# A change to a kernel

A Trainium2 kernel in raw Bass. Each change is traced through the code before it is run; then its result is given, and at the end why.

## The inputs

From the reference program:

~~~python
D_MODEL = 1024
BATCH = 1
SEQ = 512
DEPTH = 1
MEM_LEN = 256
ATT_HEADS = 16
ATT_KV_HEADS = 4
ATT_HEAD_DIM = 64
WINDOW = 128
HG_HEADS = 8
HG_DK = 128
HG_DV = D_MODEL // HG_HEADS
HG_CHUNK = 64
X_HEADS = 4
X_HEAD_DIM = D_MODEL // X_HEADS
N_GROUPS = 4
EXPERTS_PER_GROUP = 8
N_EXPERTS = N_GROUPS * EXPERTS_PER_GROUP
TOP_K = 2
EXPERT_FF = 512
EPS = 1e-6
NEG_BIG = -1e30
F_FLOOR = 1e-30
ATT_Q = ATT_HEADS * ATT_HEAD_DIM
ATT_KV = ATT_KV_HEADS * ATT_HEAD_DIM
HG_K = HG_HEADS * HG_DK
HG_V = HG_HEADS * HG_DV
IN_WIDTHS = (ATT_Q, ATT_KV, ATT_KV, HG_K, HG_K, HG_V, HG_V, D_MODEL, D_MODEL)
P_IN = ATT_Q + 2 * ATT_KV + 2 * HG_K + 2 * HG_V + 2 * D_MODEL
kernel_name = "hybrid_swa_sink_hgrn2_gated_merge_hier_moe"
_drawn_inputs = setup_inputs
def setup_inputs(seed: int = 0) -> dict:
    key = jax.random.key(seed)
    ks = jax.random.split(key, 20)
    n = jax.random.normal
    D = D_MODEL
    return {
        "x": n(ks[0], (BATCH, SEQ, D), jnp.float32),
        "mem": n(ks[1], (BATCH, MEM_LEN, D), jnp.float32),
        "mix_norm": 1.0 + 0.05 * n(ks[2], (DEPTH, D), jnp.float32),
        "w_in": n(ks[3], (DEPTH, D, P_IN), jnp.float32) * D ** -0.5,
        "b_in": 0.02 * n(ks[4], (DEPTH, P_IN), jnp.float32),
        "attn_sinks": 0.5 * n(ks[5], (DEPTH, ATT_HEADS), jnp.float32),
        "hg_lb_logits": 0.5 * n(ks[6], (DEPTH, HG_K), jnp.float32),
        "hg_out_norm": 1.0 + 0.05 * n(ks[7], (DEPTH, HG_DV), jnp.float32),
        "w_out": n(ks[8], (DEPTH, D, D), jnp.float32) * D ** -0.5,
        "cross_norm": 1.0 + 0.05 * n(ks[9], (DEPTH, D), jnp.float32),
        "mem_norm": 1.0 + 0.05 * n(ks[10], (D,), jnp.float32),
        "w_cq": n(ks[11], (DEPTH, D, D), jnp.float32) * D ** -0.5,
        "w_ckv": n(ks[12], (DEPTH, D, 2 * D), jnp.float32) * D ** -0.5,
        "w_co": n(ks[13], (DEPTH, D, D), jnp.float32) * D ** -0.5,
        "ffn_norm": 1.0 + 0.05 * n(ks[14], (DEPTH, D), jnp.float32),
        "w_router": n(ks[15], (DEPTH, D, N_GROUPS + N_EXPERTS), jnp.float32) * D ** -0.5,
        "b_router": 0.01 * n(ks[16], (DEPTH, N_GROUPS + N_EXPERTS), jnp.float32),
        "w_gate_up": n(ks[17], (DEPTH, N_EXPERTS, D, 2 * EXPERT_FF), jnp.float32) * D ** -0.5,
        "w_down": n(ks[18], (DEPTH, N_EXPERTS, EXPERT_FF, D), jnp.float32) * EXPERT_FF ** -0.5,
        "final_norm": 1.0 + 0.05 * n(ks[19], (D,), jnp.float32),
    }
def setup_inputs(seed=0):
    import zlib
    import numpy as np
    out = dict(_drawn_inputs(seed))
    spreads = {}
    factors = {'attn_sinks': 8.0,
     'cross_norm': 3.005,
     'mem_norm': 2.872,
     'ffn_norm': 2.717,
     'b_router': 6.891}
    for name, (base, spread) in spreads.items():
        noise = np.random.default_rng([zlib.crc32(name.encode()), seed]).standard_normal(out[name].shape)
        drawn = base * np.exp(spread * noise) if base else spread * noise
        out[name] = __import__('jax').numpy.asarray(drawn.astype(out[name].dtype))
    for name, factor in factors.items():
        out[name] = (out[name] * factor).astype(out[name].dtype)
    return out
~~~

## The kernel

This version passes the check below. Parts that the changes do not touch are left out, as marked.

~~~python
import numpy as np
import concourse.bass as bass
from concourse import mybir
from concourse.alu_op_type import AluOpType as ALU
from contextlib import ExitStack
F32 = mybir.dt.float32
BF16 = mybir.dt.bfloat16
I32 = mybir.dt.int32
U32 = mybir.dt.uint32
ACT = mybir.ActivationFunctionType
AX = mybir.AxisListType
P = 128
SEQ, D, MEM = 512, 1024, 256
NT, MT, KC = SEQ // P, MEM // P, D // P
HEADS, KVH, HD = 16, 4, 64
# ... lines 16 to 23 left out
SLOTS = 64
NB = 7
WB = 3
LEVELS = 7
# ... lines 28 to 32 left out
PAIR_AT = (0, 7, 15)
ITEMS = 22
VALUE_AT = 14
HALF_K, HALF_T = KC // 2, SEQ // 2
class Steps:
    def __init__(self, eng, sem, turn=0, per=0):
        self.eng, self.sem, self.base, self.per, self.n = eng, sem, turn * per, per, 0
    def did(self, ins):
        self.n += 1
        ins.then_inc(self.sem, 1)
    def sync(self):
        self.eng.wait_ge(self.sem, self.base + self.n)
    def link(self, ins):
        self.did(ins)
# ... lines 47 to 49 left out
class Order:
    def __init__(self, eng):
        self.eng, self.last = eng, None
    def ended(self, sem, value):
        self.last = (sem, value)
    def wait(self):
        if self.last:
            self.eng.wait_ge(*self.last)
            self.last = None
def build_kernel(nc, x, mem, mix_norm, w_in, b_in, attn_sinks, hg_lb_logits, hg_out_norm, w_out, cross_norm,
                 mem_norm, w_cq, w_ckv, w_co, ffn_norm, w_router, b_router, w_gate_up, w_down, final_norm, out):
    with ExitStack() as whole:
        def sb(name, shape, dt=F32, ctx=whole):
            return ctx.enter_context(nc.sbuf_tensor(name, shape, dt))
        psum = [whole.enter_context(nc.psum_tensor(f"bank{i}", [P, 512], F32)) for i in range(8)]
# ... lines 65 to 70 left out
        pass_first = sb("pass_first", [P, NT, SEQ // SLOTS - 1])
# ... lines 72 to 77 left out
        mix = x_rows[:].rearrange("p t d -> p (t d)").rearrange("p (j t) -> p j t", t=SEQ)
# ... lines 79 to 91 left out
        ring_landed = [whole.enter_context(nc.semaphore(f"ring_landed{q}")) for q in range(4)]
        mem_home, k_home = (nc.dram_tensor(n, (P, KC, MEM), F32, kind="Internal").ap() for n in ("mem_home", "k_home"))
        x_home = nc.dram_tensor("x_home", (P, NT, D), F32, kind="Internal").ap()
        x_away = whole.enter_context(nc.semaphore("x_away"))
        y_dram = nc.dram_tensor("expert_out", ((NE - LATE) * SLOTS, D), F32, kind="Internal").ap()
        x_kept = nc.dram_tensor("x_kept", (P, KC, SEQ), F32, kind="Internal").ap()
# ... lines 98 to 104 stand in the diff
        flat_0 = [w[:].rearrange("p k f -> p (k f)") for w in weights_0]
        slot_at = [flat_0[n // 4][:, n % 4 * D:(n % 4 + 1) * D].rearrange("p (k f) -> p k f", f=P) for n in range(NB)]
        i_bias = flat_0[1][:, 3 * D:4 * D]
        k_dup = flat_0[2][:, 0:KVH * SEQ].rearrange("p (h t) -> p h t", t=SEQ)
        v_kv = flat_0[2][:, KVH * SEQ:KVH * SEQ + NT * KVH * HD].rearrange("p (n f) -> p n f", n=NT)
        chunk_keep, state_keys = (flat_0[2][:, n:n + SEQ] for n in (3 * D, 3 * D + SEQ))
        win_landed = [front_scope.enter_context(nc.semaphore(f"win_landed{i}")) for i in range(NB)]
        setup_phase(nc, psum, locals())
        mixer_phase(nc, psum, locals())
        front_scope.close()
# ... lines 115 to 126 left out
def columns(w, n, first=0):
    return w[0].rearrange("(k p) f -> p k f", p=P)[:, :, first + n * P:first + (n + 1) * P]
def token_quarters(h):
    return [[h[:, a * HALF_K:(a + 1) * HALF_K, b * HALF_T:(b + 1) * HALF_T] for b in range(2)] for a in range(2)]
def setup_phase(nc, psum, v):
    g = v
    with ExitStack() as ctx:
        def sb(name, shape, dt=F32):
            return ctx.enter_context(nc.sbuf_tensor(name, shape, dt))
        def sem(name):
            return ctx.enter_context(nc.semaphore(name))
        x_t = sb("x_first", [P, KC, SEQ])
# ... lines 139 to 144 left out
        rstd = sb("rstd", [P, SEQ])
# ... lines 146 to 155 left out
        const, cols_tr, x_spilled = sem("const"), sem("cols_transposed"), sem("x_spilled")
        tr_x, tr_mem, x_got, mem_got = sem("tr_x"), sem("tr_mem"), sem("x_got"), sem("mem_got")
        squared, rooted, spread, spread_mm = sem("squared"), sem("rooted"), sem("diag_set"), sem("rstd_spread")
        lb_exp, steps, h_done, h_summed = sem("lb_exp"), sem("setup_steps"), sem("h_mix_set"), sem("h_summed")
        mm_done, evac = sem("block_mm"), sem("block_read")
        ident, ones = g["ident"], g["ones"]
        mem_cols, x_cols = slice(0, MT), slice(MT, MT + NT)
        block = ctx.enter_context(nc.Block())
# ... lines 164 to 198 left out
        def _(act):
# ... lines 200 to 205 left out
            def root(rows, n, cols, before):
                for t in range(n):
# ... lines 208 to 210 left out
                    act.activation(squares[:], rows[:, t], ACT.Square, scale=D ** -0.5,
# ... lines 212 to 222 left out
            for k in range(KC):
                act.wait_ge(tr_x, k + 1)
                act.activation(x_t[:, k], psum[4 + k % 2][:], ACT.Copy).then_inc(x_got, 1)
        @block.gpsimd
        def _(pool):
            st = Steps(pool, const)
            for t, c in ((ident, 0.0), (ones, 1.0), (g["mean_d"], 1.0 / D), (g["eps"], EPS), (g["tri"], 1.0),
                         (g["swa_mask"], 0.0), (g["level_mask"], 1.0), (g["chunk_keep"], 1.0)):
                st.did(pool.memset(t[:] if t is not g["chunk_keep"] else t, c))
            st.sync()
            st.did(pool.affine_select(out=ident[:], in_=ident[:], compare_op=ALU.not_equal, fill=1.0, base=0,
                                      pattern=[[-1, P]], channel_multiplier=1))
            st.did(pool.affine_select(out=g["tri"][:], in_=g["tri"][:], compare_op=ALU.is_gt, fill=0.0, base=0,
                                      pattern=[[1, P]], channel_multiplier=-1))
            m = g["swa_mask"]
            st.did(pool.affine_select(out=m[:], in_=m[:], compare_op=ALU.is_ge, fill=NEG, base=P,
                                      pattern=[[-1, 2 * P]], channel_multiplier=1))
            st.sync()
            st.did(pool.affine_select(out=m[:], in_=m[:], compare_op=ALU.is_gt, fill=NEG, base=0,
                                      pattern=[[1, 2 * P]], channel_multiplier=-1))
            st.did(pool.memset(g["mean_v"][:], 1.0 / P))
            ck = g["chunk_keep"]
            st.did(pool.memset(ck[:, :].rearrange("p (c t) -> p c t", t=P)[:, :, 0:1], 0.0))
            st.did(pool.iota(g["slot_row"][:], [[1, SLOTS]], base=0, channel_multiplier=0,
# ... lines 247 to 260 stand in the diff
            pool.tensor_tensor(t_1, quarter[0][1], quarter[0][0], ALU.subtract).then_inc(h_summed, 1)
            pool.tensor_tensor(t_3, quarter[1][1], quarter[0][1], ALU.subtract).then_inc(h_summed, 1)
            pool.wait_ge(h_summed, 1)
            pool.tensor_tensor(t_2, quarter[1][1], t_1, ALU.subtract).then_inc(h_summed, 1)
            pool.wait_ge(h_summed, 3)
            pool.tensor_tensor(t_4, quarter[1][0], t_2, ALU.subtract).then_inc(h_summed, 1)
# ... lines 267 to 322 left out
        def _(dve):
# ... lines 324 to 327 left out
            def root(tiles, cols, first):
                dve.wait_ge(rooted, 2 if first == 0 else 4)
                newton(dve, st, r[:, cols], a[:, cols], ss[:, cols], g["eps"][:, 0:1])
                for t in range(tiles):
                    last = dve.tensor_scalar(diag[:, t], ident[:], r[:, first + t:first + t + 1], None, ALU.mult)
                last.then_inc(spread, 1)
# ... lines 334 to 347 left out
            for c, col in enumerate((C_FH, C_QH, C_OG, C_GA, C_GH)):
                st.did(dve.tensor_scalar(pk[:, :, c], b[:, col // P:col // P + NJ], -1.0, None, ALU.mult))
            for c, col in enumerate((C_QH, C_QA, C_OG)):
                st.did(dve.tensor_copy(pk[:, :, 5 + c], b[:, col // P:col // P + NJ]))
            st.did(dve.tensor_copy(pk[:, :, 8], lb[:]))
            st.did(dve.tensor_scalar(pk[:, :, 9], lb[:], -1.0, 1.0, ALU.mult, ALU.add))
            dve.wait_ge(wide_landed, 16 * len(wide_loads))
            st.did(dve.tensor_copy(pk[:, :, 10:12], sinks[:].rearrange("p (j u) -> p j u", u=2)))
# ... lines 356 to 369 left out
            for q in range(2):
                n = KC + q
                dve.wait_ge(mm_done, n + 1)
                for u in range(2):
                    src = slice(u * HD, (u + 1) * HD)
                    for half in range(2):
                        last = dve.tensor_scalar(g["k_dup"][half * HD:(half + 1) * HD, 2 * q + u], psum[n % 4][src, :],
                                                 b[src, C_KA // P + q:C_KA // P + q + 1], None, ALU.add)
                last.then_inc(evac, 1)
            for q in range(2):
# ... lines 380 to 382 left out
                dve.tensor_tensor(g["v_kv"][:, :, c:c + P], psum[n % 4][:].rearrange("p (t f) -> p t f", f=P),
                                  v_bias[:, c:c + P].unsqueeze(1).broadcast_to([P, NT, P]), ALU.add).then_inc(evac, 1)
def mixer_phase(nc, psum, g):
    ident, eps = g["ident"], g["eps"]
    with ExitStack() as ctx:
        def sb(name, shape, dt=F32, c=ctx):
            return c.enter_context(nc.sbuf_tensor(name, shape, dt))
        mix = g["mix"]
        with ExitStack() as inner:
            def t2(name, shape=(P, SEQ)):
                return [sb(f"{name}{i}", list(shape), c=inner) for i in range(2)]
            def sem(name):
                return inner.enter_context(nc.semaphore(name))
# ... lines 396 to 401 left out
            e0, e1, f1, f2 = (v_mem_flat[:, SEQ * i:SEQ * (i + 1)] for i in range(4))
            e = [e0, e1]
            s = sb("s", [P, SEQ], c=inner)
            dd = [sb(f"dd{i}", [P, SEQ], c=inner) for i in range(4)]
            e_b = sb("e_b", [P, SEQ], c=inner)
            rr = [sb(f"rr{i}", [P, SEQ], c=inner) for i in range(4)]
            ke, qe = sb("ke", [P, SEQ], c=inner), sb("qe", [P, SEQ], c=inner)
            d_last = ke
# ... lines 410 to 416 stand in the diff
            mx, negm, rs, den = (sb(n, [P, 2, NT], c=inner) for n in ("mx", "negm", "rs", "den"))
            osq = ke
            rms, rln, tmp_att, oo = dd
            mean_v = g["mean_v"]
            h_mix = g["h_mix"]
# ... lines 422 to 426 left out
            cur, k_cur, v_cur, exps, lns, gates, prj, late = (
                sem("now_ready"), sem("k_now"), sem("v_now"), sem("gate_exp"), sem("f_ln"), sem("f_ready"),
                sem("proj_steps"), sem("att_gate_steps"))
            proj_done = sem("proj_done")
            dif, exd, mul, lev, acc = sem("diffs"), sem("decays"), sem("level_ops"), sem("level_mm"), sem("level_added")
# ... lines 432 to 438 left out
            SA, SB_, AL0, AL1, MX0, MX1 = psum[2], psum[3], psum[4], psum[5], psum[6], psum[7]
            units = [(u, n) for n in range(NT) for u in range(2)]
            def score_at(u, n):
                bank = (SA, SB_) if n < 2 else (AL0, AL1)
# ... lines 443 to 446 left out
            def halves(tile, h):
                v = tile[:].rearrange("p (b i) -> p b i", i=2 * h)
                return v[:, :, 0:h], v[:, :, h:2 * h]
            PROJ, MIX, BANKS_READ, Q_READ = 9, 22, 21, 15
            flat = g["ring_flat"][:].rearrange("p b d -> p (b d)")
# ... lines 452 to 458 stand in the diff
                return ((e0, qh[par][:]), (gg[par][:], gh), (qa[par][:], ga[par][:]))[pos]
            block = inner.enter_context(nc.Block())
            cols = (C_FH, C_QH, C_IH, C_QA, C_OG, C_GA, C_GH)
            def turns(eng, turn):
                turn(0, 0, None, 0, 0)
# ... lines 464 to 504 left out
            def _(pool):
                def sums_of(t, par, pos):
# ... lines 507 to 509 left out
                    low, high = slice(0, HALF_K), slice(HALF_K, KC)
# ... lines 511 to 522 left out
                def join(t, par, pos, i):
                    first, second = both(par, pos)
                    half, part, read = ((first[:, 0:HALF_T], parts[0], 2), (second[:, HALF_T:], parts[2], 5),
                                        (second[:, 0:HALF_T], parts[1], 6))[i]
                    pool.wait_ge(taken, ITEMS * t + PAIR_AT[pos] + read)
                    pool.tensor_tensor(half, half, part, ALU.add).then_inc(joined, 1)
                def turn(t, par, m, kv, kvn):
# ... lines 530 to 552 left out
                    pool.tensor_tensor(vh[par][:], vh[par][:],
                                       g["i_bias"][:, bass.ds(t * P, P)].unsqueeze(1).broadcast_to([P, NT, P]),
# ... lines 555 to 557 left out
                def sub(l, m, mp):
                    if l < 0:
# ... lines 560 to 562 left out
                        pool.tensor_tensor(d_last[:].rearrange("p (c t) -> p c t", t=P),
                                           bv[:, :, P - 1:P].broadcast_to([P, NT, P]), bv, ALU.subtract).then_inc(dif, 1)
# ... lines 565 to 570 left out
                    nb = SEQ // (2 * h)
                    ref = q1[:, :, 0:1].broadcast_to([P, nb, h])
# ... lines 573 to 576 left out
            def _(pe):
# ... lines 578 to 582 left out
                def product(t, par, pos, i):
                    a, b = (ring[q] for q in PAIRS_OF[pos])
                    s_1, s_2, s_4 = w_sums[(par + pos) % 2]
                    high = slice(HALF_K, KC)
# ... lines 587 to 599 left out
                def values(t):
                    pe.wait_ge(landed[2], 16 * t + 16)
                    bank = before(t, VALUE_AT)
                    for tt in range(NT):
                        cs = slice(tt * P, (tt + 1) * P)
# ... lines 605 to 643 left out
                                           ring[q][:, k], start=(k == 0), stop=(k == KC - 1))
                    mm.then_inc(items, 1)
                def level(l, m, mp):
                    pe.wait_ge(mul, 7 * m + l + 1)
                    if l in (4, 6):
                        pe.wait_ge(acc, 7 * m + l - 2)
# ... lines 650 to 658 stand in the diff
                        u, n, half = tiles[i]
                        bank = (SA, SB_)[i // 4 % 2]
                        src = sc[:, u, n, P * half:P * half + P]
                        mm = pe.transpose(bank[:, i % 4 * P:(i % 4 + 1) * P], src, ident[:])
                    mm.then_inc(ptr, 1)
                def piece(q, m, mp):
                    if q == 0:
# ... lines 666 to 670 left out
                        for u, n in units:
                            bank, c, w = score_at(u, n)
                            rows = slice(u * HD, (u + 1) * HD)
                            k0 = max(n - 1, 0) * P
                            mm = pe.matmul(bank[:, c:c + w], qa[mp][rows, n * P:(n + 1) * P], kcur[mp][rows, k0:k0 + w],
                                           start=True, stop=True)
                        mm.then_inc(qk, 1)
                        for c in range(NT):
                            cs = slice(c * P, (c + 1) * P)
# ... lines 680 to 710 left out
                    if q == 6:
                        pe.wait_ge(st_up, 3 * m + 3)
                        pe.wait_ge(acc, 7 * m + 7)
                        for c in range(NT):
                            cs = slice(c * P, (c + 1) * P)
                            mm = pe.matmul(MX0[:, cs], vh[mp][:, c], aa[:, c], start=True, stop=(c == 0))
# ... lines 717 to 732 left out
            def _(act):
                act.preload_act_table_set(LN_EXP_SET)
                def head_now(t, par, kv):
                    act.activation(now[par][:], g["pack"][:, t, :], ACT.Copy).then_inc(cur, 1)
                    act.activation(kcur[par][:], g["k_dup"][:, kv, :], ACT.Copy).then_inc(k_cur, 1)
                def later(t):
                    return not (isinstance(t, int) and t == 0)
                def read(t, par, pos, i):
                    first, second = both(par, pos)
                    at = ITEMS * t + PAIR_AT[pos] + i
                    n = 3 * t + pos
                    low, high = slice(0, HALF_T), slice(HALF_T, SEQ)
                    dst, of = ((parts[0], None), (first[:, low], 0), (parts[1], None), (second[:, high], 1), (parts[2], None),
                               (second[:, low], 1), (first[:, high], 0))[i]
# ... lines 747 to 758 left out
                    act.wait_ge(items, at + ITEMS + 1)
                    bank = psum[(PAIR_AT[pos] + i) % 2][:, 0:HALF_T]
                    c = {(0, 1): 5, (2, 0): 6, (1, 0): 7}.get((pos, of))
                    if c is None:
                        act.activation(dst, bank, ACT.Copy).then_inc(taken, 1)
# ... lines 764 to 776 left out
                def turn(t, par, m, kv, kvn):
# ... lines 778 to 819 left out
                    gate(t, par, 1, 1, gh, 4)
# ... lines 821 to 828 left out
                    act.activation(vh[par][:].rearrange("p c f -> p (c f)"), psum[VALUE_AT % 2][:],
                                   ACT.Copy).then_inc(taken, 1)
                    head(probs_out, 2, 3)
                    act.activation(vcur[par][:], g["v_kv"][:, :, bass.ds(kv * HD, HD)], ACT.Copy).then_inc(v_cur, 1)
# ... lines 833 to 838 left out
                def memory_rows(n):
                    act.wait_ge(items, ITEMS * NJ + ITEMS + n + 1)
                    act.wait_ge(proj_done, NJ)
                    for t in range(MT):
                        rows = act.activation(g["v_mem"][:, t, n * P:(n + 1) * P], psum[n % 2][:, t * P:(t + 1) * P], ACT.Copy,
                                              scale=g["mem_r"][:, t:t + 1])
                    rows.then_inc(taken, 1)
# ... lines 846 to 858 left out
                def row_exps(m, mp, first, last):
                    for u, n in units[first:last]:
                        w = slice(P if n == 0 else 0, 2 * P)
                        act.activation(sc[:, u, n, w], sc[:, u, n, w], ACT.Exp, bias=negm[:, u, n:n + 1],
                                       accum_out=rs[:, u, n:n + 1]).then_inc(pex, 1)
                def scaled(m, mp, u):
                    if u == 0:
                        act.wait_ge(den_set, m + 1)
                    for n in range(NT):
                        w = slice(P if n == 0 else 0, 2 * P)
                        act.activation(sc[:, u, n, w], sc[:, u, n, w], ACT.Copy, scale=den[:, u, n:n + 1]).then_inc(pn, 1)
                def state_rows(m, mp):
                    act.wait_ge(ke_tr, m + 1)
                    act.activation(ke_t[:].rearrange("p c k -> p (c k)"), MX1[:], ACT.Copy).then_inc(ke_ev, 1)
                def probs_out(m, mp, *which):
                    for at in which:
                        act.wait_ge(ptr, 4 * m + at + 1)
                        w = 4 if at < 3 else 2
                        act.activation(pt[:, 4 * at:4 * at + w].rearrange("p c t -> p (c t)"),
                                       (SA, SB_)[at % 2][:, 0:w * P], ACT.Copy).then_inc(pev, 1)
# ... lines 879 to 888 stand in the diff
                    act.wait_ge(om, m + 1)
                    act.activation(rln[:], SA[:], ACT.Ln, bias=eps[:, 0:1]).then_inc(osqd, 1)
                    act.wait_ge(osqd, 3 * m + 2)
                    act.activation(rms[:], rln[:], ACT.Exp, scale=-0.5).then_inc(osqd, 1)
                turns(act, turn)
            @block.vector
            def _(dve):
# ... lines 896 to 898 left out
                def turn(t, par, m, kv, kvn):
# ... lines 900 to 929 left out
                    order.last = None
                def forget(t, par, st):
# ... lines 932 to 938 left out
                    st.did(dve.tensor_scalar(f1[:], s[:], now[par][:, 8:9], FLOOR, ALU.add, ALU.max))
# ... lines 940 to 954 left out
                def out_gate(t, par, st):
# ... lines 956 to 958 left out
                    dve.tensor_scalar(s[:], gh, BIG, 1.0, ALU.min, ALU.add).then_inc(e_used, 1)
                    dve.wait_ge(e_used, 4 * t + 4)
                    st.did(dve.tensor_tensor(s[:], s[:], f1[:], ALU.mult))
                    order.ended(st.sem, st.base + st.n)
# ... lines 963 to 973 left out
                def mulq(l, m, mp):
# ... lines 975 to 980 left out
                    rk, rq = halves(rr[l % 4], h)
                    kk, qq = halves(kh[mp], h)[0], halves(qh[mp], h)[1]
                    dve.tensor_tensor(rk, kk, dk, ALU.mult)
                    dve.tensor_tensor(rq, qq, dq, ALU.mult).then_inc(mul, 1)
                    order.ended(mul, 7 * m + l + 1)
                def add(l, m, mst_, n):
                    order.wait()
                    if l == 2:
# ... lines 989 to 1004 stand in the diff
                    if q == 0:
                        dve.wait_ge(qk, m + 1)
                        dve.wait_ge(diag, m + 1)
                        dve.tensor_tensor(aa[:], MX0[:].rearrange("p (c t) -> p c t", t=P),
                                          ident[:].unsqueeze(1).broadcast_to([P, NT, P]), ALU.mult).then_inc(ke_r, 1)
                        for i, (u, n) in enumerate(units):
                            bank, c, w = score_at(u, n)
                            o = 2 * P - w
                            k.did(dve.tensor_tensor_reduce(sc[:, u, n, o:], bank[:, c:c + w], g["swa_mask"][:, o:],
                                                           ATT_SCALE, NEG, ALU.add, ALU.max, mx[:, u, n:n + 1]))
                        k.sync()
                        sink = now[mp][:, 10:12].unsqueeze(2).broadcast_to([P, 2, NT])
                        k.link(dve.tensor_tensor(mx[:], mx[:], sink, ALU.max))
                        k.did(dve.tensor_tensor(den[:], sink, mx[:], ALU.subtract))
                        dve.tensor_scalar(negm[:], mx[:], -1.0, None, ALU.mult).then_inc(mxs, 1)
                        order.ended(mxs, m + 1)
                    if q == 1:
                        dve.wait_ge(exd, 9 * m + 2)
                        dve.tensor_tensor(ke[:], kh[mp][:], d_last[:], ALU.mult).then_inc(ke_r, 1)
                        k.did(dve.tensor_tensor(qe[:], qh[mp][:], e_b[:], ALU.mult))
                        order.ended(k.sem, k.base + k.n)
# ... lines 1026 to 1039 left out
                    if q == 4:
# ... lines 1041 to 1044 left out
                        for c in range(3):
                            if c == 0:
                                last = dve.tensor_copy(state[:, 0], MX0[:, 0:P])
                            else:
                                last = dve.scalar_tensor_tensor(state[:, c], state[:, c - 1],
                                                                e_b[:, c * P + P - 1:c * P + P],
                                                                MX0[:, c * P:(c + 1) * P], ALU.mult, ALU.add)
                            last.then_inc(st_up, 1)
# ... lines 1053 to 1057 left out
                    if q == 6:
                        dve.wait_ge(pvd, m + 1)
                        order.wait()
                        k.did(dve.tensor_tensor(tmp_att[:], MX1[:], ga[mp][:], ALU.mult))
# ... lines 1062 to 1068 left out
def cross_phase(nc, psum, g):
    ident, eps, mix = g["ident"], g["eps"], g["mix"]
    R = g["routing"]
    NR = NG + NE
    with ExitStack() as ctx:
        def sb(name, shape, dt=F32):
            return ctx.enter_context(nc.sbuf_tensor(name, shape, dt))
        def sem(name):
            return ctx.enter_context(nc.semaphore(name))
        def over(tile, width):
            return tile[:].rearrange("p k f -> p (k f)").rearrange("p (k t) -> p k t", t=width)
        x_t = sb("x_t", [P, KC, SEQ])
        h_rows, k_mem, v_mem, ring, x_rows = g["h_rows"], g["k_mem"], g["v_mem"], g["ring"], g["x_rows"]
        W1, W2 = g["weights"][1], g["weights"][2]
        hg, q_x, o_x = over(W1[0], SEQ), over(W1[1], SEQ), over(W2[2], SEQ)
        sq = o_x
        sc = [over(W2[0], MEM)[:, NT * i:NT * (i + 1)] for i in range(2)]
        pt = [over(W2[0], SEQ)[:, 2 * MT + MT * i:2 * MT + MT * (i + 1)] for i in range(2)]
        ln, r = sb("ln_c", [P, SEQ]), sb("r_c", [P, SEQ])
# ... lines 1088 to 1098 left out
        scores, maxed, exped, normed, turned, rows, outs, taken = (
# ... lines 1100 to 1112 left out
        both = ln[:, 0:NT * NE].rearrange("p (t e) -> p t e", e=NE)
        rev = sb("rev", [P, EPG])
        ROUTE_EXP = (3, 21)
        LOGITS = (psum[2], psum[3], psum[6], psum[7])
        block = ctx.enter_context(nc.Block())
# ... lines 1118 to 1142 left out
        def _(pool):
            pool.iota(rev[:], [[-1, EPG]], base=EPG, channel_multiplier=0,
# ... lines 1145 to 1152 left out
        def _(pe):
# ... lines 1154 to 1178 left out
            def turn_probs(h):
                pe.wait_ge(normed, h + 1)
                for m in range(MT):
                    if h:
                        pe.wait_ge(rows, MT * h - MT + m + 1)
# ... lines 1184 to 1187 left out
            def values(h):
                pe.wait_ge(rows, MT * (h + 1))
# ... lines 1190 to 1198 left out
            def route_rows(n):
                pe.wait_ge(evac, 2 * KC + n + 1)
                if n == 0:
# ... lines 1202 to 1204 left out
                    pe.wait_ge(rows, MT * XH)
# ... lines 1206 to 1237 left out
            first, second = 2 * KC, 2 * KC + 1
            block_in(first)
            pe.wait_ge(taken, 6)
            dense_ks(first, o_x, early)
            turn_probs(3)
            block_in(second)
            dense_ks(second, o_x, early)
            values(3)
            pe.wait_ge(taken, 8)
            dense_ks(first, o_x, late).then_inc(mm_done, 1)
            dense_ks(second, o_x, late).then_inc(mm_done, 1)
# ... lines 1249 to 1267 left out
        def _(act):
# ... lines 1269 to 1272 left out
            for k in range(KC):
                act.wait_ge(evac, k + 1)
                act.activation(hg[:, k], x_t[:, k], ACT.Copy, scale=g["g_cross"][:, k:k + 1]).then_inc(hg_set, 1)
# ... lines 1276 to 1280 left out
            for h in range(XH):
# ... lines 1282 to 1288 left out
                def rows_of(h):
                    for m in range(MT):
# ... lines 1291 to 1293 left out
                        act.activation(pt[h % 2][:, m], psum[4 + m][:], ACT.Copy).then_inc(rows, 1)
                rows_of(h)
            for n in range(KC):
                act.wait_ge(back, n + 1)
                here = x_rows[:, :, n * P:(n + 1) * P]
                act.activation(here, psum[4 + n % 2][:].rearrange("p (t f) -> p t f", f=P), ACT.Copy).then_inc(back_got, 1)
# ... lines 1300 to 1311 left out
            for t in range(NT):
                act.activation(h_rows[:, t], h_rows[:, t], ACT.Copy, scale=r_s[:, t:t + 1]).then_inc(scaled, 1)
# ... lines 1314 to 1318 left out
        def _(dve):
# ... lines 1320 to 1326 left out
            def maxes(h):
                dve.wait_ge(scores, h + 1)
                for b in range(2):
                    st.did(dve.tensor_reduce(mx[:, h, 2 * b:2 * b + 2],
# ... lines 1331 to 1333 left out
            def probs(h):
                dve.wait_ge(exped, NT * (h + 1))
                st.link(dve.reciprocal(den[:, h], rs[:, h]))
                dve.tensor_tensor(sc[h % 2], sc[h % 2], den[:, h].unsqueeze(2).broadcast_to([P, NT, MEM]),
# ... lines 1338 to 1346 left out
            dve.tensor_tensor(w_r[:], w_r[:], g["g_ffn"].unsqueeze(2).broadcast_to([P, KC, NR]), ALU.mult).then_inc(w_r_set, 1)
# ... lines 1348 to 1371 left out
            def rows_scaled(n):
                dve.wait_ge(back_got, n + 1)
                c = slice(n * P, (n + 1) * P)
                dve.tensor_tensor(h_rows[:, :, c], x_rows[:, :, c],
                                  gf_row[:, c].unsqueeze(1).broadcast_to([P, NT, P]), ALU.mult).then_inc(back_got_v, 1)
# ... lines 1377 to 1393 left out
            for t in range(NT):
                last = dve.scalar_tensor_tensor(lg[:, t], LOGITS[t][:, 0:NR], r_s[:, t:t + 1], g["router_b"][:],
                                                ALU.mult, ALU.add)
            k.link(last)
            gl = lg[:, :, 0:NG]
            def bc(t, n):
                return t[:].unsqueeze(2).broadcast_to([P, NT, n])
            k.link(dve.tensor_reduce(g1[:], gl, AX.X, ALU.max))
            k.did(dve.tensor_tensor(gp[:], gl, bc(g1, NG), ALU.subtract))
            assert k.n == ROUTE_EXP[0]
            def first_max(one, values, top, n):
                k.link(dve.tensor_tensor(one, values, bc(top, n), ALU.is_equal))
                k.link(dve.tensor_tensor(one, one, rev[:, 0:n].unsqueeze(1).broadcast_to([P, NT, n]), ALU.mult))
# ... lines 1407 to 1409 left out
            grp = geq[:].unsqueeze(3).broadcast_to([P, NT, NG, EPG])
# ... lines 1411 to 1419 left out
            k.did(dve.tensor_tensor(sel1.rearrange("p t (g e) -> p t g e", e=EPG), grp,
                                    oh1[:].unsqueeze(2).broadcast_to([P, NT, NG, EPG]), ALU.mult))
            k.did(dve.tensor_tensor(sel2.rearrange("p t (g e) -> p t g e", e=EPG), grp,
                                    oh2[:].unsqueeze(2).broadcast_to([P, NT, NG, EPG]), ALU.mult))
# ... lines 1424 to 1430 left out
            k.did(dve.tensor_tensor(R["weight_1"][:], m1[:], g1[:], ALU.mult))
# ... lines 1432 to 1438 left out
            k.did(dve.tensor_scalar(R["at_slot"][:], pr, -far, None, ALU.add))
# ... lines 1440 to 1442 left out
CHUNKS = {"gate_up_lo": ("w_gate_up", 0, 0), "gate_up_hi": ("w_gate_up", 1, 1), "down": ("w_down", None, 2)}
def load_chunk(eng, g, e, w, name):
    source, half, at = CHUNKS[name]
    dst = g["weights"][w][at][:]
# ... lines 1447 to 1458 left out
def expert_phase(nc, psum, g):
    ident, h_rows = g["ident"], g["h_rows"]
    R = g["routing"]
    y_dram = g["y_dram"]
    y_over = nc.dram_tensor("over_out", (NE * (SEQ - SLOTS), D), F32, kind="Internal").ap()
    FC = FF // P
    with ExitStack() as ctx:
        def sb(name, shape, dt=F32, c=ctx):
            return c.enter_context(nc.sbuf_tensor(name, shape, dt))
        def sem(name, c=ctx):
            return c.enter_context(nc.semaphore(name))
# ... lines 1470 to 1498 left out
        in_pass = sb("in_pass", [P, NT, SEQ // SLOTS - 1])
# ... lines 1500 to 1502 left out
        def pick(dve, e, q, at):
            return dve.tensor_tensor(sel[q][:] if whole_rows(e) else sel_16[q], g["slot_row"][:].unsqueeze(1).broadcast_to([P, NT, SLOTS]),
                                     at[:, :, bass.ds(e, 1)].broadcast_to([P, NT, SLOTS]), ALU.is_equal)
        def gather(pe, q, bank, whole=False):
# ... lines 1507 to 1515 left out
        def turn_rows(pe, bank):
            for c in range(KC // 2):
                own = xr[:].rearrange("r (p c) -> r c p", c=KC // 2)
                mm = pe.transpose(bank[:, c * P:(c + 1) * P], own[:, c], ident[:])
# ... lines 1520 to 1528 left out
        def turn_hidden(pe, q, bank):
            for c in range(2):
                own = hh[q][:].rearrange("r (p c) -> r c p", c=2)
                mm = pe.transpose(bank[:, c * P:(c + 1) * P], own[:, c], ident[:])
            return mm
        def take_hidden(act, q, bank):
            return act.activation(h_t[q].rearrange("p c h s -> p (c h s)"), bank[:, 0:2 * P], ACT.Copy)
        def down(pe, q, w, bank, swapped=False):
            for f in range(FC):
                half, c = divmod(f, 2)
                for n in range(2):
                    at = 1 - n if swapped else n
# ... lines 1541 to 1547 left out
        with ExitStack() as inner:
# ... lines 1549 to 1590 left out
            def tensor_main(pe):
# ... lines 1592 to 1612 left out
                def late_table(n):
# ... lines 1614 to 1618 left out
                    for t in range(NT):
                        for j in range(LATE):
                            at = j if n == 0 else 1 - j
# ... lines 1622 to 1624 left out
                def turn(e, q, w, i, j):
                    pe.wait_ge(gath_got, e + 1)
                    after(pe, hid, e - 1)
                    first = isinstance(e, int) and e == 0
# ... lines 1629 to 1650 left out
            def scalar_main(act):
                act.preload_act_table_set(LN_EXP_SET)
                def take(e, q):
                    act.wait_ge(turned, e + 1)
                    after(act, gu_mm, e - 1)
                    act.activation(xg[q][:].rearrange("p c h s -> p (c h s)"), G[:], ACT.Copy).then_inc(gath_got, 1)
                def gathered_rows(e):
                    act.wait_ge(gathered, e + 1)
                    after(act, turned, e)
                    act.activation(xr[:], R_[:], ACT.Copy).then_inc(xr_got, 1)
                def rows_out(e, q, i):
                    act.wait_ge(dn_mm, e + 1)
                    if isinstance(e, int) and e >= NE - LATE:
                        act.wait_ge(stored[1], 16 * (PAIRS - 1))
                        for n in range(2):
                            rows = slice((q ^ n) * SLOTS, (q ^ n) * SLOTS + SLOTS)
                            act.activation(late_yy[n][rows, :], Y[q][rows, :], ACT.Copy).then_inc(y_got if n else late_got, 1)
                        return
                    after(act, stored[q], 16 * i)
                    act.activation(yy[q][:], Y[q][:], ACT.Copy).then_inc(y_got, 1)
# ... lines 1671 to 1690 left out
                def late_rows_of(n):
                    act.wait_ge(maxrow_got, n + 2)
                    act.wait_ge(dn_mm, NE - 2)
                    act.activation(late_turned[n].rearrange("p t s -> p (t s)"), R_[:], ACT.Copy).then_inc(late_got, 1)
# ... lines 1695 to 1737 left out
            def gpsimd_main(pool):
                pool.iota(e_base[:], [[SLOTS, NE]], base=0, channel_multiplier=0,
                          allow_small_or_imprecise_dtypes=True).then_inc(e_base_set, 1)
                for half in range(2):
                    rows = slice(half * SLOTS, (half + 1) * SLOTS)
# ... lines 1743 to 1812 left out
            last = finish_phase(nc, psum, g, locals(), inner)
# ... lines 1814 to 1837 left out
def overflow_pass(nc, psum, g, v, ctx):
    R = g["routing"]
# ... lines 1840 to 1850 left out
    used = ctx.enter_context(nc.semaphore("over_steps"))
# ... lines 1852 to 1856 left out
    def turns(eng, longest, turn, then=None):
# ... lines 1858 to 1886 left out
    def scalar_over(act, longest):
        act.sem_inc(stored, 32)
        def turn(p, e, n):
            act.wait_ge(gathered, n + NE + 1)
            act.activation(xr[:], R_[:], ACT.Copy).then_inc(xr_got, 1)
            act.wait_ge(turned, n + NE + 1)
            act.activation(xg[:].rearrange("p c h s -> p (c h s)"), G[:], ACT.Copy).then_inc(got, 1)
# ... lines 1894 to 1898 left out
            act.activation(yy[:], Y[:], ACT.Copy).then_inc(y_got, 1)
# ... lines 1900 to 1922 left out
def finish_phase(nc, psum, g, v, ctx):
    x_rows, eps, R = g["h_rows"], g["eps"], g["routing"]
    y_dram, y_stored = v["y_dram"], v["stored"]
    def sb(name, shape, dt=F32):
        return ctx.enter_context(nc.sbuf_tensor(name, shape, dt))
    def sem(name):
        return ctx.enter_context(nc.semaphore(name))
# ... lines 1930 to 1940 left out
    def gpsimd_last(pool):
# ... lines 1942 to 1954 left out
        with pool.If(longest >= SLOTS):
            pool.wait_ge(v["over_stored"], 32 + 32 * (SEQ // SLOTS - 1) * NE)
# ... lines 1957 to 1989 left out
    def vector_last(dve):
        k = Steps(dve, v["table_steps"], 1, v["TABLE"] + 1 + NT)
        dve.wait_ge(g_landed, 16)
        for t in range(NT):
# ... lines 1994 to 1996 left out
            for n, bank in enumerate(sum_banks(t)):
                half = slice(n * 512, (n + 1) * 512)
                last = dve.scalar_tensor_tensor(y2[:, t, half], bank[:], rf[:, c], final_g[:, half], ALU.mult, ALU.mult)
            last.then_inc(done, 1)
# ... lines 2001 to 2031 left out
~~~

## The check

Each version is built for the chip and then run in the instruction-level simulator with its race detector on. The run must end, and the outputs must be finite and agree with the reference within bounds. A version can fail by a data race, a semaphore race, a deadlock, NaN or inf, wrong values, a read of memory that it has not written, or a refusal by the build. The simulator fills memory that was never written with NaN and refuses most reads of bytes that still belong to an earlier tile.

## Change 1, to the kernel above

~~~diff
--- before.py
+++ after.py
@@ -98,7 +98,7 @@
         front_scope = ExitStack()
         pack = sb("pack", [P, NJ, 12], ctx=front_scope)
         swa_mask = sb("swa_mask", [P, 2 * P], ctx=front_scope)
-        level_mask = sb("level_mask", [P, LEVELS, 64], ctx=front_scope)
+        level_mask = sb("level_mask", [P, LEVELS, 32], ctx=front_scope)
         h_mix = sb("h_mix", [P, KC, SEQ], ctx=front_scope)
         mean_v = sb("mean_v", [P, P], ctx=front_scope)
         h_sums = sb("h_sums", [P, 4, HALF_K, HALF_T], ctx=front_scope)
@@ -247,14 +247,15 @@
                              allow_small_or_imprecise_dtypes=True))
             st.did(pool.iota(g["pass_first"][:], [[0, NT], [SLOTS, SEQ // SLOTS - 1]], base=SLOTS,
                              channel_multiplier=0, allow_small_or_imprecise_dtypes=True))
-            for l in range(LEVELS):
+            for l in range(1, LEVELS):
                 h = 64 >> l
-                lm = g["level_mask"][:, l].rearrange("p (b i) -> p b i", i=h)
-                st.did(pool.affine_select(out=lm, in_=lm, compare_op=ALU.is_ge, fill=0.0, base=0,
-                                          pattern=[[-2 * h, 64 // h], [0, h]], channel_multiplier=1))
-                st.sync()
-                st.did(pool.affine_select(out=lm, in_=lm, compare_op=ALU.is_ge, fill=0.0, base=h - 1,
-                                          pattern=[[2 * h, 64 // h], [0, h]], channel_multiplier=-1))
+                for u in range(2):
+                    lm = g["level_mask"][u * 64:(u + 1) * 64, l].rearrange("p (b i) -> p b i", i=h)
+                    st.did(pool.affine_select(out=lm, in_=lm, compare_op=ALU.is_ge, fill=0.0, base=0,
+                                              pattern=[[-2 * h, 32 // h], [0, h]], channel_multiplier=1))
+                    st.sync()
+                    st.did(pool.affine_select(out=lm, in_=lm, compare_op=ALU.is_ge, fill=0.0, base=h - 1,
+                                              pattern=[[2 * h, 32 // h], [0, h]], channel_multiplier=-1))
             quarter = token_quarters(h_mix)
             t_1, t_2, t_3, t_4 = (g["h_sums"][:, i] for i in range(4))
             pool.wait_ge(h_done, KC)
@@ -410,7 +411,8 @@
             ke_t = g["state_keys"].rearrange("p (t f) -> p t f", f=P)
             state = sb("state", [P, 3, P], c=inner)
             aa = sb("aa", [P, NT, P], c=inner)
-            tmp = sb("tmp", [P, 2, NT, 64], c=inner)
+            tmp = sb("tmp", [P, 2, NT, 32], c=inner)
+            gate_exp = sb("gate_exp", [P, SEQ], c=inner)
             sc = g["kv_rows"][:, 0:2].rearrange("p u (n k) -> p u n k", k=2 * P)
             mem_t = g["h_sums"][:, 1:3].rearrange("p i k t -> p (i k t)").rearrange("p (k t) -> p k t", t=MEM)
             pt = sb("pt", [P, 14, P], c=inner)
@@ -452,7 +454,7 @@
             w_sums = [[flat[:, (3 * i + n) * SEQ:(3 * i + n + 1) * SEQ].rearrange("p (k f) -> p k f", f=P) for n in range(3)]
                       for i in range(2)]
             parts = [flat[:, 6 * SEQ + n * HALF_T:6 * SEQ + (n + 1) * HALF_T] for n in range(3)]
-            gh = tmp[:].rearrange("p l c t -> p (l c t)")
+            gh = gate_exp[:]
             quarter = token_quarters(h_mix)
             t_1, t_2, t_3, t_4 = (g["h_sums"][:, i] for i in range(4))
             def both(par, pos):
@@ -650,9 +652,16 @@
                     h = 64 >> l
                     bank, c0 = (AL0, AL1)[l // 2 % 2], 256 * (l % 2)
                     for c in range(NT):
-                        rv = rr[l % 4][:, c * P:(c + 1) * P].rearrange("p (b h) -> p b h", h=2 * h)[:, :, h:2 * h]
-                        mm = pe.matmul(bank[:, c0 + c * 64:c0 + c * 64 + 64], rr[l % 4][:, c * P:(c + 1) * P], rv,
-                                       start=True, stop=True)
+                        if l == 0:
+                            at = c * P
+                            mm = pe.matmul(bank[0:64, c0 + c * 64:c0 + (c + 1) * 64], rr[0][:, at:at + 64],
+                                           rr[0][:, at + 64:at + P], start=True, stop=True)
+                            continue
+                        for u in range(2):
+                            own = rr[l % 4][:, c * P + u * 64:c * P + (u + 1) * 64]
+                            rv = own.rearrange("p (b h) -> p b h", h=2 * h)[:, :, h:2 * h]
+                            mm = pe.matmul(bank[u * 64:(u + 1) * 64, c0 + c * 32:c0 + (c + 1) * 32], own, rv,
+                                           start=True, stop=True)
                     mm.then_inc(lev, 1)
                 def transposes(first, last):
                     for i in range(first, last):
@@ -879,10 +888,11 @@
                 def levels_out(m, mp):
                     act.wait_ge(lev, 7 * m + 2)
                     act.wait_ge(ke_r, 2 * m + 1)
-                    first, second = (AL0[:, n * 256:(n + 1) * 256].rearrange("p (c t) -> p c t", t=64) for n in range(2))
+                    first = AL0[:, 0:256].rearrange("p (c t) -> p c t", t=64)
+                    second = AL0[:, 256:384].rearrange("p (c t) -> p c t", t=32)
                     act.activation(aa[0:64, :, 64:128], first[0:64], ACT.Copy).then_inc(acc, 1)
-                    act.activation(aa[0:32, :, 32:64], second[0:32, :, 0:32], ACT.Copy)
-                    act.activation(aa[64:96, :, 96:128], second[64:96, :, 32:64], ACT.Copy).then_inc(acc, 1)
+                    act.activation(aa[0:32, :, 32:64], second[0:32], ACT.Copy)
+                    act.activation(aa[64:96, :, 96:128], second[64:96], ACT.Copy).then_inc(acc, 1)
                 def normed(m, mp):
                     act.wait_ge(ost, m + 1)
                     act.activation(osq[:], MX0[:], ACT.Square).then_inc(osqd, 1)
@@ -989,16 +999,20 @@
                         dve.wait_ge(acc, 7 * m + 2)
                     dve.wait_ge(lev, 7 * m + l + n)
                     bank = (AL0, AL1)[l // 2 % 2]
+                    own = bank[:, 0:n * 256].rearrange("p (l x) -> p l x", l=n)[:, :, 0:NT * 32]
                     mst_.link(dve.tensor_tensor(
-                        tmp[:, 0:n], bank[:, 0:n * 256].rearrange("p (l c t) -> p l c t", l=n, t=64),
-                        g["level_mask"][:, l:l + n].unsqueeze(2).broadcast_to([P, n, NT, 64]), ALU.mult))
+                        tmp[:, 0:n], own.rearrange("p l (c t) -> p l c t", t=32),
+                        g["level_mask"][:, l:l + n].unsqueeze(2).broadcast_to([P, n, NT, 32]), ALU.mult))
                     for i in range(l, l + n):
                         h = 64 >> i
-                        av = aa[:].rearrange("p c (b i) -> p c b i", i=2 * h)[:, :, :, h:2 * h]
                         if i > l:
                             dve.wait_ge(acc, 7 * m + i)
-                        dve.tensor_tensor(av, av, tmp[:, i - l].rearrange("p c (b i) -> p c b i", i=h),
-                                          ALU.add).then_inc(acc, 1)
+                        for u in range(2):
+                            rows = slice(u * 64, (u + 1) * 64)
+                            av = aa[rows, :, rows].rearrange("p c (b i) -> p c b i", i=2 * h)[:, :, :, h:2 * h]
+                            last = dve.tensor_tensor(av, av, tmp[rows, i - l].rearrange("p c (b i) -> p c b i", i=h),
+                                                     ALU.add)
+                        last.then_inc(acc, 1)
                     order.ended(acc, 7 * m + l + n)
                 def piece(q, m, mp, k):
                     order.wait()
~~~

### Trace

1. The diff, hunk by hunk.
- Hunk 1: `level_mask` shrinks from [P, 7, 64] to [P, 7, 32].
- Hunk 2: Pool builds masks for l = 1..6 per partition half u, four `affine_select` per level instead of two, all counted on `const` through `st.did`.
- Hunk 3: `tmp` becomes [P, 2, NT, 32]; new SBUF tile `gate_exp` [P, SEQ].
- Hunk 4: `gh` points to `gate_exp` instead of `tmp`.
- Hunk 5: level matmuls on AL0/AL1: 64×64 at l = 0, otherwise two per chunk into partitions u·64 and 32 columns; `lev`.
- Hunk 6: ScalarE `levels_out` reads `second` as AL0[:, 256:384]; `acc`.
- Hunk 7: VectorE `add` masks 128 columns per level and adds per half; `acc`.

2. Does the count on `const` change? Before: 8 memsets, then 3 selects, then select, two memsets, two iotas: 16, plus 7·2 = 14, total 30. After: 16 + 6·2·2 = 40. The waiters of `const` stand in lines left out, so whether they use a literal value is not visible. A literal of 30 would now be met after seven of the twelve half-masks (levels 1 to 3 and half of level 4). The last `st.sync()` before the loop covers only 11 increments, yet `level_mask` was memset among the first 8, ahead of the first `st.sync()`, which waits for it, so the in-place selects start on written data.

3. Ordering inside the mask loop. For (l, u): first select, `st.sync()`, second select on the same region. The next pair starts without a sync, but it touches another partition half or another level's 32 columns, so the regions are disjoint. `level_mask` is read only in `mixer_phase`, in a later block.

4. Mask values. With l = 2, h = 16, `lm` is [64, 2, 16]. The first select keeps p − 32b ≥ 0, the second 15 + 32b − p ≥ 0: rows 0..15 for b = 0, rows 32..47 for b = 1. With l = 6, h = 1: b runs to 31, row p = 2b kept. This is right for u = 1 only if the channel index counts from the access pattern's first partition. With absolute partitions 64..127, the second select needs p ≤ 47 at l = 2 and would zero the whole upper half. The Trainium skill does not say which index `affine_select` uses. The question stays open; it is a risk of wrong values, not a shown fault.

5. The matmuls against the old product. Old: out[s, column (b, i)] over all 128 tokens of chunk c, masked to s in the first half of block b. For l ≥ 1 a block is 2h ≤ 64 tokens, so it never crosses the boundary at 64. New: `own` is [128, 64], `rv` is [128, 32/h, h] = 32 columns, output is 64 partitions × 32 columns starting at partition u·64. Lhs and rhs both start at SBUF partition 0, so the row position is 0 and the column position is 0 or 64, both legal. Both writes come from the same row tile, on disjoint quadrants (0-1 and 2-3). Columns: l = 1, c0 = 256, c = 0..3 gives 256..384; l = 2 gives AL1 0..128; l = 3 AL1 256..384; l = 6, 6 // 2 % 2 = 1, AL1 0..128. Every matmul has `start=True, stop=True`; the Trainium skill, "PSUM — Partial Sum Buffer", states that the first flag clears bits and not data, so neighbours in the bank keep their values. At l = 0, rows 0..63 (keys) against columns 64..127 (queries) fill AL0[0:64, 0:256]. `mm.then_inc(lev, 1)` sits on the last matmul, once per level, and matmuls complete in program order.

6. Does any reader touch PSUM that is no longer written? `first[0:64]` reads only partitions 0..63, all written at l = 0. `second[0:32]` at l = 1, h = 32: keys 0..31 against queries 32..63, into `aa[0:32, :, 32:64]`. `second[64:96]`: keys 64..95 against queries 96..127, into `aa[64:96, :, 96:128]`. Both lie in columns 256..384. In `add`, n = 2 gives columns 0..128 and 256..384 on all 128 partitions, written by u = 0 and u = 1; n = 1 gives 0..128. The `l == 2` wait on `acc` 7m + 2 shows that levels 0 and 1 go through ScalarE, so the unbuilt mask of level 0 is not used. No unwritten read.

7. The split add. For i = 2, `aa[rows, :, rows]` is [64, 4, 64], viewed as [64, 4, 2, 32], upper halves [64, 4, 2, 16]; `tmp[rows, 0]` is [64, 4, 2, 16]. Both SBUF inputs start at partition 0 or both at 64, so the same-quadrant rule of the Trainium skill, "VectorE: DVE Perf Modes", holds. `mst_.link` increments and, by the name's use before dependent reads, waits; its last line is left out. `acc` still rises once per level: m = 0 gives 2 from ScalarE, then 3, 4, 5, 6, 7.

8. Is the u = 0 add, which carries no increment, ordered before later readers? It writes `aa[0:64]`; the next level reads and writes overlapping columns after `dve.wait_ge(acc, 7 * m + i)`, and PE reads `aa` after `acc` 7m + 7. The increment is on the u = 1 add, issued behind it on the VectorE queue, which the PSUM page calls strict FIFO; that page claims completion order explicitly only for matmuls. Both adds are equal in size on one in-order datapath, and the u = 1 add reads nothing that u = 0 writes, so no read-after-write exists between the neighbours. The increment on the later one stands for both.

9. Off-diagonal parts of `aa`. The old add put masked zeros into `aa[64:128, :, 0:64]` and similar; now they are untouched. They are written at q == 0 by `dve.tensor_tensor(aa[:], MX0..., ident...)`, whole tile, so they hold zeros.

10. `gate_exp`. `gh` is `second` of pair pos = 1: ScalarE writes `second[:, high]` at i = 3 and `second[:, low]` at i = 5, Pool joins, then `gate` and `out_gate` read. It is written under its own name before it is read. Removing the alias with `tmp` removes sharing; the semaphore named "gate_exp" is a different kind of object, a possible name clash that the printed lines do not settle.

11. Space per partition: `level_mask` 1792 → 896 B (−896), `tmp` 2048 → 1024 B (−1024), `gate_exp` +2048 B: net +128 B. The total cannot be formed.

12. Weighing. No printed line yields a certain fault. Open points, in the order met: +128 B or the name at build; waiters of `const` at 40 instead of 30; the channel index on partitions 64..127, which would give wrong values. The riskiest new access is the masked read of `level_mask[64:128]`, closed by `base=h - 1` with `32 // h` blocks if the index is relative to the slice. The forecast is a pass.

Verdict before the run: it passes the check (chance of passing: 70 in 100).

### Result

The version failed with a data race.

~~~text
RaceCondition: Serialization hazard (Pool instruction with Q7 core 0 reading SBUF partitions 64-79 then Pool instruction with Q7 core 4 reading SBUF partitions 64-79): the earlier instruction is Pool instruction #45 and engine Pool is only synchronized with Pool instructions through #44 when the current instruction issues; two Q7 cores both reading, or both writing, the same 16 SBUF partitions at the same time can corrupt data and hang the Pool engine (seen on trn2 hardware). Make the Pool engine wait for the earlier instruction's completion before it issues the current one.
Earlier instruction:
I-203 :  PL TensorScalarAffineSelect wait:S[const]>=39 out=[dt.float32@level_mask_set+14528:[[224, 64], [1, 32]]] in=[R[Pool_zero], dt.float32@level_mask_set+14528:[[224, 64], [1, 32]]] base=0 pattern=[[2, 32], [0, 1]] channel_multiplier=-1 compare_op=AluOpType.is_ge fill_value=nan  update:S[const]++1
Current instruction:
I-205 :  PL TensorTensor wait:S[h_mix_set]>=8 out=[dt.float32@h_sums_set:[[4096, 128], [1, 1024]]] in=[dt.float32@h_mix_set+256:[[4096, 128], [512, 4], [1, 256]], dt.float32@h_mix_set:[[4096, 128], [512, 4], [1, 256]]] op=AluOpType.subtract  update:S[h_summed]++1
~~~

## Trying a fix

The earlier instruction, I-203 (Pool #45), is the last mask select, l = 6 and u = 1. It waits for `const` at 39 and raises it to 40: 16 plus 6·2·2. Its operand starts at partition 64, and Pool counts Q7 cores from there, so core 0 reads partitions 64-79. The current one, I-205, is the `t_1` subtraction over all 128 partitions, where core 4 reads 64-79. It waits only for `h_mix_set` at 8, so Pool is known finished through #44. The slice `u * 64:(u + 1) * 64` in the mask loop set this off; full-height selects kept core 4 there. A repair needs a Pool wait for 40 before I-205. Inside the loop, half-height selects keep the same cores, and the first `u = 0` sync covers the preceding full-height iotas, so only the exit needs one.

~~~diff
--- before.py
+++ after.py
@@ -259,4 +259,5 @@
             quarter = token_quarters(h_mix)
             t_1, t_2, t_3, t_4 = (g["h_sums"][:, i] for i in range(4))
+            st.sync()
             pool.wait_ge(h_done, KC)
             pool.tensor_tensor(t_1, quarter[0][1], quarter[0][0], ALU.subtract).then_inc(h_summed, 1)
~~~

The added `st.sync()` waits for `const` at 40, which includes the last select, so no half-height Pool instruction is open when the full-height subtraction issues. It adds no increment and no space, and Pool's own earlier selects supply the count, so it cannot deadlock. What remains is what the race hid: the channel index of the upper-half masks, left-out waiters of `const`, and the split adds and matmuls, none yet judged by values. A pass is likelier than not. Chance of passing: 77 in 100.

The patched version passed the check.

The run confirms the cure: the added `st.sync()` orders the last half-height select before the subtraction, and the outputs then agree with the reference within bounds, though the patched version was not run on a chip. The change is kept whole. What is given up is any overlap of that last select with the first subtraction. The printed code shows no other place to mend.

## Why change 1 failed

The rule comes from the message: two Q7 cores must not both read, or both write, the same 16 partitions at once, whichever tiles they touch. The kernel before the change also had no wait at this place. It was protected because each select spanned 128 partitions, as the subtraction does, so each core met only its own partitions.

The trace in hindsight. Step 3 checked neighbours only inside the loop and closed on addresses: "it touches another partition half or another level's 32 columns, so the regions are disjoint". Disjoint bytes do not make consecutive Pool instructions independent. Its sentence that `level_mask` is read only in `mixer_phase` is false: each select reads it in place through `in_=lm`, and such a read is one side of the reported hazard. No step visited the exit of the loop, so "No printed line yields a certain fault" in step 12 is wrong: the printed code goes from a select on partitions 64..127 to a 128-partition `pool.tensor_tensor` with no wait on `const`.

Step 9 holds for `aa[64:128, :, 0:64]` only: `levels_out` writes the products of level 0 into the other off-diagonal part, `aa[0:64, :, 64:128]`, so that part does not stay zero.

The counts of 30 and 40 in step 2 hold. The patched version keeps the lines behind the open points of steps 2, 4, 10 and 11 and passes. For step 4 this means that the simulator counts the channel index from the first partition of the slice, since by that step's own arithmetic absolute partitions would have zeroed the upper half at l = 2.

To carry over. When a change gives a Pool compute instruction another start partition, check the Pool instructions before and after it, including those past the end of a loop. Count the Q7 cores from each operand's start partition: where two different cores would both read, or both write, the same partitions, the later instruction must be ordered behind the earlier one's completion, even on a different tile. A wait that already gives this order is enough.
